# A change to a kernel

A Trainium2 kernel in raw Bass. Each change is traced through the code before it is run; then its result is given, and at the end why.

## The inputs

From the reference program:

~~~python
D_MODEL = 1024
BATCH = 1
SEQ = 256
DEPTH = 2
D_MIX = D_MODEL
D_FF = 2816
NSA_HEADS = 8
NSA_KV_GROUPS = 2
NSA_HEAD_DIM = 64
NSA_GROUP_SIZE = NSA_HEADS // NSA_KV_GROUPS
NSA_OUT = NSA_HEADS * NSA_HEAD_DIM
NSA_KV_DIM = NSA_KV_GROUPS * NSA_HEAD_DIM
CMP_BLOCK = 32
CMP_STRIDE = 16
SLC_BLOCK = 64
SLC_TOPK = 8
WINDOW = 512
Q_BLOCK = 128
POOL_WINDOWS = (2, 4, 8, 16)
POOL_GROUPS = 4
POOL_GROUP_DIM = 64
POOL_DIM = POOL_GROUPS * POOL_GROUP_DIM
GLA_HEADS = 4
GLA_KEY_DIM = 32
GLA_VAL_DIM = 64
GLA_GATE_RANK = 16
GLA_TAU = 16.0
GLA_CHUNK = 64
GLA_QK = GLA_HEADS * GLA_KEY_DIM
GLA_OUT = GLA_HEADS * GLA_VAL_DIM
IN_SPLITS = (NSA_OUT, NSA_KV_DIM, NSA_KV_DIM, NSA_KV_DIM, NSA_KV_DIM, NSA_KV_DIM, NSA_KV_DIM,
             3 * NSA_HEADS, POOL_DIM, GLA_QK, GLA_QK, GLA_OUT, GLA_GATE_RANK, GLA_OUT)
D_IN = NSA_OUT + 6 * NSA_KV_DIM + 3 * NSA_HEADS + POOL_DIM + 2 * GLA_QK + 2 * GLA_OUT + GLA_GATE_RANK
ALPHA = (2.0 * DEPTH) ** 0.25
LN_EPS = 1e-5
def setup_inputs(seed=0):
    out = dict(first_inputs(seed))
    for name, value in second_inputs(seed + 1).items():
        if name != "x":
            out[name + "_2"] = value
    return out
def setup_inputs(seed=0):
    import zlib
    import numpy as np
    out = dict(_drawn_inputs(seed))
    spreads = {}
    factors = {'cmp_pe': 3.684,
     'gla_ba': 3.363,
     'gla_norm_g': 3.501,
     'ada_b_2': 2.834,
     'ln_mix_b_2': 3.331,
     'ln_ffn_g_2': 8.388,
     'ln_ffn_b_2': 9.415,
     'mlstm_conv_b_2': 4.379,
     'mlstm_norm_w_2': 35.122,
     'mlstm_skip_2': 42.294,
     's5_lambda_re_2': 64.0,
     's5_lambda_im_2': 54.36,
     's5_b_re_2': 47.824,
     's5_b_im_2': 63.448,
     's5_c_re_2': 63.232,
     's5_c_im_2': 49.792,
     's5_log_dt_2': 40.752,
     's5_b_glu_2': 23.86,
     'ln_mix_g_2': 3.007}
    for name, (base, spread) in spreads.items():
        noise = np.random.default_rng([zlib.crc32(name.encode()), seed]).standard_normal(out[name].shape)
        drawn = base * np.exp(spread * noise) if base else spread * noise
        out[name] = __import__('jax').numpy.asarray(drawn.astype(out[name].dtype))
    for name, factor in factors.items():
        out[name] = (out[name] * factor).astype(out[name].dtype)
    return out
~~~

## The kernel

This version passes the check below. Parts that the changes do not touch are left out, as marked.

~~~python
from contextlib import ExitStack
import numpy as np
import concourse.bass as bass
from concourse import mybir
F32 = mybir.dt.float32
F32R = mybir.dt.float32r
U32 = mybir.dt.uint32
ALU = mybir.AluOpType
ACT = mybir.ActivationFunctionType
AX_X = mybir.AxisListType.X
P = 128
SEQ = 256
NT = SEQ // P
D = 1024
KD = D // P
DEPTH = 2
D_FF = 2816
CHUNK = 512
# ... lines 19 to 26 left out
HEADS, HD, GROUPS = 8, 64, 2
REP = HEADS // GROUPS
# ... lines 29 to 31 left out
GLA_H, GLA_K, GLA_V, GLA_CHUNK, GLA_TAU = 4, 32, 64, 64, 16.0
# ... lines 33 to 46 left out
SLOTS = 4
SLOT = KD * CHUNK
# ... lines 49 to 81 left out
    at, cols, start = {}, [], 0
    for name, a in parts.items():
        a = np.asarray(a, np.float32)
        at[name] = (start, a.shape[1])
# ... lines 86 to 90 left out
        self.sem, self.value = sem, 0
# ... lines 92 to 96 left out
class Events:
    def __init__(self, sem, names):
        self.sem, self.names = sem, list(names)
        self.at = {n: i + 1 for i, n in enumerate(self.names)}
        assert len(self.at) == len(self.names)
        self.made = 0
    def inc(self, name, rep=0):
        assert self.at[name] + rep * len(self.names) == self.made + 1, (name, self.names[self.made % len(self.names)])
        self.made += 1
        return self.sem, 1
    def after(self, name, rep=0):
        return self.sem, rep * len(self.names) + self.at[name]
class Panel:
    def __init__(self, slot, landed, over, before):
        self.slot, self.landed, self.over, self.before = slot, landed, over, before
class Ring:
    def __init__(self, freed):
        self.freed, self.uses, self.landed = freed, [0] * (SLOTS + 1), [[0, 0] for _ in range(SLOTS + 1)]
        self.over, self.next = [[None, None] for _ in range(SLOTS + 1)], 0
    def take(self, slot=None, dmas=1, over=None):
        if slot is None:
            slot = self.next
            self.next = (slot + 1) % SLOTS
        self.landed[slot][0] += 16 * dmas
        if over is None:
            self.uses[slot] += 1
            over = self.freed[slot], self.uses[slot]
        before, self.over[slot] = self.over[slot], [over, over]
        return Panel(slot, self.landed[slot][0], over, [b for i, b in enumerate(before) if b is not None and b not in before[:i]])
    def take_place(self, place, over):
        slot, at = divmod(place, 2)
        self.landed[slot][at] += 16
        before, self.over[slot][at] = self.over[slot][at], over
# ... lines 130 to 132 left out
        self.place, self.landed, self.before = place, landed, before
TAIL = SLOTS
# ... lines 135 to 142 left out
HALF = SLOT // 2
UPPERS = 3
STAGES = ["ffn0", "ln0", "mix0", "ln1", "ffn1", "ln2", "ffn2", "ln3", "mix1", "ln4", "ffn3", "ln5",
          "mlstm", "ln6", "ffn4", "ln7", "s5", "ln8", "moe", "ln9"]
def build_program(nc, A, out, const_at, upto=None):
    stages = STAGES if upto is None else STAGES[:STAGES.index(upto) + 1]
    with ExitStack() as ctx:
        program(nc, A, out, const_at, stages, ctx)
def program(nc, A, out, const_at, stages, ctx):
    def sb(name, shape, dt=F32):
        return ctx.enter_context(nc.sbuf_tensor(name, shape, dt))
    def sem(name):
        return ctx.enter_context(nc.semaphore(name))
    psum = ctx.enter_context(nc.psum_tensor("psum", [P, 8, 512], F32))
# ... lines 157 to 170 left out
    cols_b = sb("cols_b", [P, 110])
# ... lines 172 to 181 left out
    ada_gb = sb("ada_gb", [8, CHUNK])
    over = sb("over", [1, 1], mybir.dt.int32)
# ... lines 184 to 189 left out
    places = (("ring", [P, SLOTS, SLOT]), ("tail", [P, HALF]), ("xT", [P, KD, SEQ]), ("z", [P, NT, D]), ("arena", [P, ARENA]))
    with ExitStack() as named:
        ring, tail, xT, z, arena = (named.enter_context(nc.sbuf_tensor(n, shape, F32)) for n, shape in places)
    ring_r, tail_r, xT_r, z_r, arena_r = (sb(n + "_r", shape, F32R) for n, shape in places)
    class Carve:
        def __init__(self, start=0, end=ARENA, of=None):
            self.at, self.end, self.of = start, end, arena if of is None else of
        def take(self, *dims, parts=P):
            n = int(np.prod(dims))
            v = self.of[0:parts, self.at:self.at + n]
            self.at += n
            assert self.at <= self.end, (self.at, self.end)
            if len(dims) == 1:
                return v
            names = "abcd"[:len(dims)]
            return v.rearrange(f"p ({' '.join(names)}) -> p {' '.join(names)}", **dict(zip(names[1:], dims[1:])))
    cv = Carve()
# ... lines 207 to 223 left out
    acc_done = sem("acc_done")
# ... lines 225 to 247 left out
    mixP = Events(sem("mix_pe"), ["ga", "gqk", "pre", "gv", "gr", "q0", "q1", "kdT", "at", "kskw", "dS", "vs", "vwgl", "kcvc",
                                  "gla0", "gla1", "s0", "s1", "cmp1", "t0", "t1", "v0", "s2", "v1", "s3", "cmp2", "sc",
                                  "t2", "u", "s4", "v2", "pool1", "t3", "pool2", "v3", "s5", "pcT", "oC", "t4", "oc0",
                                  "v4", "t5", "oc1", "wo0"])
    mixA = Events(sem("mix_act"), ["ga", "abs", "ex", "ln1", "eb", "enb", "ekd", "sr", "q0", "q1", "kdT", "kskw", "vs", "vw",
                                   "gates", "sq0", "sq1", "ss_std", "e0", "e1", "pT0", "pT1", "g1", "e2", "e3", "pT2",
                                   "pc_exp", "u", "pool1", "pT3", "e4", "pool2", "pcT", "oC", "oT0", "pT4", "e5", "pT5",
                                   "oT1"])
# ... lines 256 to 261 stand in the diff
    mlP = Events(sem("ml_pe"), [f"in{j}" for j in range(9)] + ["reps"] + [f"in{j}" for j in range(9, 16)] +
                 ["gates", "v0", "v1", "gsel"] + [f"v{j}" for j in range(2, 8)] + ["F"] + [f"q{j}" for j in six] +
                 ["abc", "q6", "q7", "S0", "S1", "T0", "T1"] + [f"n{j}" for j in eight] + [f"h{i}" for i in turned] +
                 ["wo0", "wo1", "wo2"])
    mlA = Events(sem("ml_act"), ["up0", "up1", "xh0", "xh1"] + [n for j in eight for n in (f"up{j + 2}", f"in{j}")] +
# ... lines 267 to 269 left out
    mlV = Events(sem("ml_dve"), ["lo0", "xl0", "xl1", "lo1", "bd_v", "spread"] +
# ... lines 271 to 275 left out
    mlG = Events(sem("ml_pool"), ["zeros"] + [f"y{i}" for i in turned])
# ... lines 277 to 305 left out
    def s5_dve_order():
# ... lines 307 to 315 left out
        return names + ["xl0", f"y{KD - 2}", "low0", f"y{KD - 1}", "xl1", "low1", "bias_low"] + [f"low{i}" for i in range(2, 8)]
    s5P = Events(sem("s5_pe"), [f"bt{i}" for i in range(4)] + s5_pe_order() +
                 ["gate00", "gate01", "val00", "val01", "gate10", "val10", "gate11", "val11"])
    s5A = Events(sem("s5_act"), ["dt", "mag", "abs", "cos", "mag2"] + [f"bt{i}" for i in range(4)] + s5_act_order() +
                 ["ones", "bias", "up0", "up1", "up2", "gelu1", "xh1", "up3", "sig00", "sig01"] +
                 [f"up{i}" for i in range(4, 8)] + ["sig10", "sig11"])
    s5V = Events(sem("s5_dve"), ["lam_dt", "turn", "b_wide", "b_next"] + s5_dve_order())
    s5G = Events(sem("s5_pool"), ["ct_clear"] + [n for k in range(KD) for n in (f"x{2 * k}", f"x{2 * k + 1}", f"c{k}")])
    rg = Ring(ring_freed)
    PN = {}
    def plan_ffn(key):
        base = FFN_HALVES * (5 if key == "moe" else key)
        for i in range(FFN_HALVES):
            PN[key, i] = rg.take_place(PLACE_OF[i], (halves_used, base + i + 1))
        PN[key, "upper"] = [rg.take(slot, dmas=0, over=(halves_used, base + FFN_HALVES)) for slot in (3, TAIL)]
        rg.next = 2
    STRIDE = {}
    for st in stages:
        if st.startswith("ffn"):
# ... lines 335 to 340 stand in the diff
                PN["mix", l, "in", i] = rg.take(i % 3, dmas=HEADS if i == Q_PANEL else 1, over=mixP.after(PANEL_END[i], l))
            PN["mix", l, "out", 0] = rg.take(1, dmas=GROUPS + 1, over=mixP.after("wo0", l))
            PN["mix", l, "out", 1] = rg.take(2, dmas=GROUPS + 1, over=(acc_done, 1 + l))
        elif st == "mlstm":
            for i in range(8):
                PN["ml", "in", i] = rg.take(i % 3, over=mlP.after(f"in{2 * i + 1}"))
            PN["ml", "upper"] = [rg.take(slot, dmas=0, over=mlP.after("in15")) for slot in (3, TAIL)]
            rg.next = 0
            for name, slot, last_use in (("bd", 0, "q7"), ("s", 2, "h00")):
                PN["ml", "scratch_" + name] = rg.take(slot, dmas=0, over=mlP.after(last_use))
            for i, slot in enumerate((3, 0, 1, 2)):
                PN["ml", "out", i] = rg.take(slot, over=mlP.after(f"wo{i}") if i < 3 else (acc_done, 3))
        elif st == "s5":
            for name in "sx":
                PN["s5", "scratch_" + name] = rg.take(dmas=0, over=s5P.after("y7") if name == "x" else s5G.after(f"x{S5_UNITS - 1}"))
            for i in range(4):
                PN["s5", "glu", i] = rg.take(i, over=s5P.after(("gate01", "val01", "gate11", "val11")[i]))
        elif st == "moe":
            MOE_BEFORE = [list(o) for o in rg.over]
            before = [list(n) for n in rg.landed]
            plan_ffn("moe")
            STRIDE["landed"] = [[b - a for a, b in zip(was, now)] for was, now in zip(before, rg.landed)]
            for i in range(PLACES):
                sem_, n = rg.over[i // 2][i % 2]
                PN["moe", i].before = sem_, n - FFN_HALVES
    def slot_of(pn):
        return tail if pn.slot == TAIL else ring[:, pn.slot, :]
    def landed(pn):
        return ring_landed[pn.slot], pn.landed
    def landed_half(pn, e=None):
        slot, at = divmod(pn.place, 2)
        n = pn.landed if e is None else e * STRIDE["landed"][slot][at] + pn.landed
        return (ring_landed, half_landed)[at][slot], n
    def place(pn, of=None):
        slot, at = divmod(pn.place, 2)
        return (ring if of is None else of)[:, slot, at * HALF:(at + 1) * HALF]
    def panel(pn, k, w, first=0):
        return slot_of(pn)[:, first:first + k * w].rearrange("p (k w) -> p k w", w=w)
    def load_panel(sp, pn, pieces):
        for freed, n in pn.before:
            sp.wait_ge(freed, n)
        for dst, src in pieces:
            sp.dma_start(dst, src).then_inc(ring_landed[pn.slot], 16)
    def load_half(sp, pn, src, e=None):
        if pn.before is not None:
            freed, n = pn.before
            sp.wait_ge(freed, n if e is None else e * FFN_HALVES + n)
# ... lines 388 to 418 left out
    def mix_params_sp(sp):
        def load(dst, src):
            load_param(sp, mix_params_landed, NMIX, dst, src)
        ada_b = A["ada_b_2"].rearrange("l (v r n) -> l v r n", v=6, n=CHUNK)
# ... lines 423 to 442 left out
    def columns_act(act):
        act.wait_ge(param_cols, 4)
        act.copy(cols_a[:, :], psum[:, 0, 0:120]).then_inc(param_ready, 1)
        act.copy(cols_b[:, :], psum[:, 1, 0:110]).then_inc(param_ready, 1)
        act.copy(lam[:, :], psum[:, 2, 0:96]).then_inc(param_ready, 1)
        act.copy(pe_col[:, :, :], psum[:, 3, 0:4 * CMP_BLOCK].rearrange("p (v j) -> p v j", v=4)).then_inc(param_ready, 1)
        act.wait_ge(param_ready, 4)
        act.activation(cond[:, :], cols_b[:, 96:104], ACT.Silu).then_inc(param_ready, 1)
# ... lines 451 to 486 left out
    def copy_xT_act(act, q, t):
        for b in range(2):
# ... lines 489 to 492 left out
            act.copy(dst, psum[:, i, :].rearrange("p (k n) -> p k n", k=4)).then_inc(xT_ready, 1)
# ... lines 494 to 511 left out
    def split_xT_dve(dve, q, t):
        for b in range(2):
# ... lines 514 to 516 left out
            dve.tensor_tensor(xT_r[:, part[0], part[1]], psum[:, i, :].rearrange("p (k n) -> p k n", k=4),
                              xh[:, t, part[0], :], ALU.subtract).then_inc(xl_ready, 1)
    def split_u_act(act, n, t):
        act.wait_ge(xT_ready, 4 * (7 if n == 0 else 9) + 2 * (t + 1))
        act.copy(xh[:, t, :, :], xT[:, :, t * P:(t + 1) * P]).then_inc(xh_ready, 1)
    def split_u_dve(dve, n, t):
        part = slice(t * P, (t + 1) * P)
        dve.wait_ge(xh_ready, NT * n + t + 1)
        dve.tensor_tensor(xT_r[:, :, part], xT[:, :, part], xh[:, t, :, :], ALU.subtract).then_inc(xl_ready, 2)
# ... lines 526 to 605 left out
    cv = Carve(of=arena_r)
    hT = cv.take(FT, SEQ)
    hTl = cv.take(FT, SEQ)
    cv = Carve(cv.at)
# ... lines 610 to 614 left out
    cv = Carve(ada_w_end - 2 * HALF)
# ... lines 616 to 622 left out
    xh = z_r[:, :, :].rearrange("p t (k n) -> p t k n", k=KD)
    upper = [ring_r[:, 3, 0:HALF], ring_r[:, 3, HALF:], tail_r[:, :]]
    cv = Carve(of=arena_r)
# ... lines 626 to 629 left out
    cv = Carve(cv.at)
    pick = cv.take(NT, P)
    spread = cv.take(NT, P)
    cv = Carve(cv.at, of=arena_r)
# ... lines 634 to 637 left out
    class Pass:
# ... lines 639 to 658 left out
        def before(self, g, lag=2):
# ... lines 660 to 682 left out
    def ffn_pe(pe, r):
# ... lines 684 to 689 left out
        def half_up(i):
            kind, c, j = half_of(i)
            low = place(PN[key, i], ring_r)
# ... lines 693 to 697 left out
            low = low.rearrange("p (k n) -> p k n", n=w)
# ... lines 699 to 753 left out
        def last_halves():
            q = [q for q in FFN_OF if FFN_OF[q] == r.n][0]
            last = range(FFN_HALVES - UPPERS, FFN_HALVES)
            for t in range(tiles):
                for i in last:
# ... lines 759 to 762 left out
                    low = place(PN[key, i], ring_r).rearrange("p (f n) -> p f n", n=D)
# ... lines 764 to 774 left out
        def half_down(i):
            f0 = half_of(i)[1]
            low = place(PN[key, i], ring_r)
            pe.wait_ge(lower_ready, r.halves + (i + 1))
            up_ = upper[i % UPPERS].rearrange("p (f n) -> p f n", n=D)
            low = low.rearrange("p (f n) -> p f n", n=D)
# ... lines 781 to 856 left out
    def upper_act(act, r, i):
        act.wait_ge(*landed_half(PN[r.key, i], r.e))
        before = PN[r.key, "upper"][i // 2].before if r.e is None and i < UPPERS else []
# ... lines 860 to 864 left out
        act.copy(upper[i % UPPERS], place(PN[r.key, i])).then_inc(upper_ready, 1)
    def lower_dve(dve, r, i):
        raw, low = place(PN[r.key, i]), place(PN[r.key, i], ring_r)
        dve.wait_ge(upper_ready, r.halves + (i + 1))
        dve.tensor_tensor(low, raw, upper[i % UPPERS], ALU.subtract).then_inc(lower_ready, 1)
# ... lines 870 to 912 left out
    def ffn_dve(dve, step, r):
        tiles = r.tiles
        def hidden(c):
# ... lines 916 to 918 left out
            for t in range(tiles):
                g = tiles * c + t
                v = r.before(g)
                if v is not None:
# ... lines 923 to 926 left out
        def lower_h(c):
            nf = CHUNKS[c][1] // P
            for t in range(tiles):
                part = slice(4 * c, 4 * c + nf), slice(t * P, (t + 1) * P)
                dve.wait_ge(hT_ready, r.first + (tiles * c + t + 1))
                dve.tensor_tensor(r.hTl[:, part[0], part[1]],
                                  r.banks(c, t)[0][:, 0:nf * P].rearrange("p (f n) -> p f n", f=nf),
                                  r.hT[:, part[0], part[1]], ALU.subtract).then_inc(hL_ready, 1)
        has_mod = r.n is not None and r.n < 4
        for i in range(FFN_HALVES):
            if i == UP_HALVES - 1 and r.e is None:
                lower_h(NC - 2)
            if i + 2 < FFN_HALVES:
                if i > 0 or r.n is None:
                    lower_dve(dve, r, i + 2)
            elif r.e is not None:
                with dve.If(r.e < EXPERTS - 1):
                    lower_dve(dve, r.next(), i + 2 - FFN_HALVES)
            if i - 1 in GATE_END and GATE_END[i - 1] > 0 or i == UP_HALVES + 1:
                c = GATE_END[i - 1] - 1 if i - 1 in GATE_END else NC - 1
                if i != UP_HALVES - 1 or r.e is not None:
# ... lines 948 to 971 left out
    def ada(dve, step, n, c, j):
# ... lines 973 to 978 left out
        sums = ada_acc[:, j * (CHUNK // 2):(j + 1) * (CHUNK // 2)]
# ... lines 980 to 990 left out
    def mod_out(dve, n, c, sums):
# ... lines 992 to 1000 left out
        else:
            bias = cols_b[:, l * 48 + a * 4:l * 48 + a * 4 + 4]
            dve.scalar_tensor_tensor(mod_col[:, l, v, part * 4:part * 4 + 4], sums[:, 0:4],
                                     1.0 if v in (1, 4) else 0.0, bias, ALU.add, ALU.add).then_inc(mod_ready, 1)
    def load_ada(pool, i):
        l, a = divmod(i, 12)
        for j in range(2):
            if i > 0:
                pool.wait_ge(ada_ready, 2 * i - 1 + j)
            c0 = a * CHUNK + j * (CHUNK // 2)
            pool.dma_start(ada_w[:, j, :, :], rows(A["ada_w_2"][l])[:, :, c0:c0 + CHUNK // 2]).then_inc(ada_landed[j], 16)
    def gate_pool(pool, n):
        for c in range(NC):
# ... lines 1014 to 1020 left out
            if v in (2, 5):
                j = 2 * (2 * l + v // 3) + part
                pool.wait_ge(mod_ready, i + 1)
                pool.dma_start(gate_dram[j // 2:j // 2 + 1, part * CHUNK:(part + 1) * CHUNK],
                               gate_row[0:1, j % 2, :]).then_inc(gate_stored, 16)
    cv = Carve()
    qT = cv.take(REP, SEQ)
    kT = cv.take(2, SEQ)
    vv = cv.take(2, NT, P)
    gates = cv.take(NT, 3 * HEADS)
    zc = cv.take(2, 2, SEQ)
    g1 = cv.take(2, CMP_STRIDE)
    g1rep = cv.take(HEADS, CMP_STRIDE)
# ... lines 1034 to 1039 stand in the diff
    sr = cv.take(NT, GLA_H * GLA_V)
    gl_min, gl_abs, gl_b, gl_eb, gl_enb, gl_ekd = (cv.take(SEQ) for _ in range(6))
    gl_q, gl_k, gl_kd = (cv.take(SEQ) for _ in range(3))
    kdT = cv.take(NT, P)
    s_blk = cv.take(4, GLA_H * GLA_V)
# ... lines 1045 to 1048 left out
    oC = cv.take(NT, GLA_H * GLA_V)
    pooledT = cv.take(2, SEQ)
    pT = cv.take(2, 2 * CHUNK)
    p_sb = cv.take(2, 2 * CHUNK)
    pc = cv.take(NT, HEADS, CMP_STRIDE)
    pc_max = cv.take(NT * HEADS)
    pc_sum = cv.take(NT * HEADS)
    pcT = cv.take(NT, P)
    nmax = cv.take(6, HEADS)
    rsum = cv.take(6, HEADS)
    o_w = cv.take(6, HEADS)
# ... lines 1060 to 1067 stand in the diff
        w = rows(A["w_in"][l])
        for i, (c0, n) in enumerate(IN_PANELS):
            if i == 3:
                pn = PN["mix", l, "w1"]
                dst = slot_of(pn).rearrange("p (v j o) -> p v j o", v=2, o=HD)
                load_panel(sp, pn, [(dst[d * HD:(d + 1) * HD, v], A["cmp_w1"][l, v].rearrange("(j d) o -> d j o", d=HD))
                                    for v in range(2) for d in range(2)])
            pn = PN["mix", l, "in", i]
            if i == Q_PANEL:
                dst = panel(pn, KD, n).rearrange("p k (r g d) -> p k r g d", r=REP, g=GROUPS)
                src = w[:, :, 0:n].rearrange("p k (g r d) -> p k g r d", g=GROUPS, r=REP)
                load_panel(sp, pn, [(dst[:, :, r, g, :], src[:, :, g, r, :]) for r in range(REP) for g in range(GROUPS)])
            else:
                load_panel(sp, pn, [(panel(pn, KD, n), w[:, :, c0:c0 + n])])
        for i in range(2):
            pn = PN["mix", l, "out", i]
            cols = slice(i * CHUNK, (i + 1) * CHUNK)
            attended = A["w_out"][l][0:NSA, cols].rearrange("(g r d) n -> g d r n", g=GROUPS, r=REP)
            dst = panel(pn, KD, CHUNK)
            load_panel(sp, pn, [(dst[g * HD:(g + 1) * HD, 0:REP, :], attended[g]) for g in range(GROUPS)] +
                       [(dst[:, REP:KD, :], rows(A["w_out"][l])[:, REP:KD, cols])])
# ... lines 1089 to 1093 left out
    def mix_acc(t):
        first = 0 if t == 0 else 6
        return psum[:, first:first + 2, :].rearrange("p b n -> p (b n)")
    def mix_pe(pe, l, q):
        def features(dst, i, first, m):
            w = IN_PANELS[i][1]
            pe.wait_ge(*landed(pn[i]))
            for k in range(KD):
                mm = pe.matmul(dst, panel(pn[i], KD, w)[:, k, first:first + m], xT[:, k, :], start=k == 0, stop=k == KD - 1)
            return mm
        def tokens(dst, i, first, m, t):
            w = IN_PANELS[i][1]
            pe.wait_ge(*landed(pn[i]))
            for k in range(KD):
                mm = pe.matmul(dst, xT[:, k, t * P:(t + 1) * P], panel(pn[i], KD, w)[:, k, first:first + m],
# ... lines 1109 to 1126 left out
        def turn_p(i):
            t, b, r0, nr, nk, at = unit(i)
            pe.wait_ge(*mixV.after(f"p{i}", l))
            for g in range(GROUPS):
                for j in range(nr):
                    for kt in range(t + 1):
                        from_, to = g * CHUNK + j * nk + kt * P, kt * nr * P + j * P
                        mm = pe.transpose(bank(at + g)[:, to:to + P], p_sb[:, i % 2, from_:from_ + P], ident)
            mm.then_inc(*mixP.inc(f"t{i}", l))
        def values(i):
# ... lines 1137 to 1140 left out
            for kt in range(t + 1):
                for g in range(GROUPS):
                    from_ = g * CHUNK + kt * nr * P
                    mm = pe.matmul(bank(1 + 2 * t)[group_rows(g), cols], vv[:, b, kt, g * HD:(g + 1) * HD],
                                   pT[:, i % 2, from_:from_ + nr * P], start=i == 0, stop=True, skip_group_check=True)
            return mm
        def compressed(t):
            for r in range(REP):
                mm = pe.matmul(bank(1 + 2 * t)[:, r * P:(r + 1) * P], vblk[:, r, :, :].rearrange("p g d -> p (g d)"),
# ... lines 1150 to 1161 stand in the diff
        pe.wait_ge(xT_ready, 4 * q + 2)
        tokens(half(4, 0), 0, 256, 256, 0)
        tokens(half(5, 0), 1, 16, 256, 0)
        turn_x(pe, q, 1)
        wait_xT(pe, q)
# ... lines 1167 to 1173 left out
        for r in range(REP):
# ... lines 1175 to 1193 left out
        for n, dst in enumerate((half(5, 1), half(4, 0), half(5, 0))):
# ... lines 1195 to 1222 left out
        w1 = PN["mix", l, "w1"]
        pe.wait_ge(*landed(w1))
# ... lines 1225 to 1248 left out
        pe.wait_ge(*mixV.after("oC1", l))
        tokens(half(3, 0), 5, 0, 256, 0)
        pe.wait_ge(*mixV.after("vblk", l))
        for t in range(NT):
            for r in range(REP):
                for g in range(GROUPS):
                    at = (0 if g else SEQ) + (t * REP + r) * CMP_STRIDE
# ... lines 1256 to 1280 left out
        mm.then_inc(*mixP.inc("pool2", l))
# ... lines 1282 to 1288 left out
        for t in range(NT):
            for j in range(2):
                mm = pe.transpose(bank(2)[:, (2 * t + j) * P:(2 * t + j + 1) * P], oC[:, t, j * P:(j + 1) * P], ident)
        mm.then_inc(*mixP.inc("oC", l))
        turn_p(4)
        compressed(0)
        pe.wait_ge(*mixA.after("oT0", l))
# ... lines 1296 to 1302 left out
        pe.wait_ge(*mixA.after("oT1", l))
        mixed(1, 0, range(KD)).then_inc(*mixP.inc("wo0", l))
        mixed(1, 1, range(KD)).then_inc(acc_done, 1)
    def mix_act(act, step, l):
        act.wait_ge(*mixP.after("ga", l))
        act.copy(gaT[0:16, :], bank(0)[0:16, 0:SEQ]).then_inc(*mixA.inc("ga", l))
# ... lines 1309 to 1321 left out
        for i in range(2):
            act.wait_ge(*mixP.after(f"q{i}", l))
            act.mul(qT[:, 2 * i:2 * i + 2, :], bank(6 + i).rearrange("p (r n) -> p r n", r=2), HD ** -0.5)\
               .then_inc(*mixA.inc(f"q{i}", l))
        act.wait_ge(*mixP.after("kdT", l))
        act.copy(kdT[:, :, :], bank(5)[:, 0:256].rearrange("p (t c) -> p t c", t=NT)).then_inc(*mixA.inc("kdT", l))
        act.wait_ge(*mixP.after("kskw", l))
        act.copy(kT[:, :, :], bank(6).rearrange("p (b n) -> p b n", b=2)).then_inc(*mixA.inc("kskw", l))
        act.wait_ge(*mixP.after("vs", l))
        act.copy(vv[:, 0], bank(7)[:, 0:256].rearrange("p (t d) -> p t d", t=NT)).then_inc(*mixA.inc("vs", l))
        act.wait_ge(*mixP.after("vwgl", l))
        vwgl = bank(0).rearrange("p (t c) -> p t c", t=NT)
        act.copy(vv[:, 1], vwgl[:, :, 0:P]).then_inc(*mixA.inc("vw", l))
# ... lines 1335 to 1350 left out
        def copy_p(i):
            at = 4 + 2 * (i % 2)
            act.wait_ge(*mixP.after(f"t{i}", l))
            if i >= 2:
                act.wait_ge(*mixP.after(f"v{i - 2}", l))
# ... lines 1356 to 1372 stand in the diff
        act.activation(pc[:, :, :, :], pc[:, :, :, :], ACT.Exp).then_inc(*mixA.inc("pc_exp", l))
        act.wait_ge(*mixP.after("u", l))
        act.copy(u_sb[:, :, :], bank(3).rearrange("p (t c) -> p t c", t=NT)).then_inc(*mixA.inc("u", l))
# ... lines 1376 to 1393 stand in the diff
    def mix_dve(dve, step, l):
        def link(ins):
            ins.then_inc(*step.one())
            dve.wait_ge(*step.now())
        dve.wait_ge(mix_params_landed, NMIX[0])
# ... lines 1399 to 1401 left out
        dve.tensor_scalar(gl_min, bank(0)[:, SEQ:2 * SEQ], cols_b[:, 108 + l:109 + l], None, ALU.add)\
# ... lines 1403 to 1405 left out
        link(dve.scalar_tensor_tensor(gl_min, gl_min, 0.0, gl_abs, ALU.min, ALU.subtract))
# ... lines 1407 to 1409 left out
        dve.tensor_tensor(gl_ekd.rearrange("p (n c) -> p n c", c=GLA_CHUNK),
                          b4[:, :, GLA_CHUNK - 1:GLA_CHUNK].to_broadcast([P, 4, GLA_CHUNK]), b4, ALU.subtract)\
# ... lines 1412 to 1427 left out
        for n, (of, first) in enumerate(((5, SEQ), (4, 0), (5, 0))):
            for hh in range(GLA_H):
                part, cols = slice(hh * GLA_K, (hh + 1) * GLA_K), slice(hh * GLA_V, (hh + 1) * GLA_V)
                dS = bank(of)[part, first:first + SEQ][:, cols]
# ... lines 1432 to 1470 left out
        def copy_p(i):
# ... lines 1472 to 1474 left out
            dve.tensor_copy(pT[:, i % 2, CHUNK:2 * CHUNK], bank(5 + 2 * (i % 2))).then_inc(*mixV.inc(f"pT{i}", l))
# ... lines 1476 to 1480 left out
        for t in range(NT):
            link(dve.tensor_tensor(oC[:, t, :].rearrange("p (h d) -> p h d", d=GLA_V),
                                   bank(1 + 2 * t)[:, 0:256].rearrange("p (h d) -> p h d", d=GLA_V),
                                   ss[:, t, :].unsqueeze(2).to_broadcast([P, GLA_H, GLA_V]), ALU.mult))
            dve.tensor_tensor(oC[:, t, :], oC[:, t, :], sr[:, t, :], ALU.mult).then_inc(*mixV.inc(f"oC{t}", l))
        probs(0)
        probs(1)
# ... lines 1488 to 1493 stand in the diff
        largest(3)
        dve.wait_ge(*mixP.after("cmp2", l))
        dve.tensor_copy(kcT, bank(0)[:, 64:64 + CMP_STRIDE]).then_inc(*mixV.inc("kcT", l))
        dve.tensor_tensor(vblk[:, :, :, :].rearrange("p r g d -> p g r d"),
                          bank(0)[:, P:2 * P].rearrange("p (g d) -> p g d", g=GROUPS).unsqueeze(2)
# ... lines 1499 to 1504 stand in the diff
            first = 0 if g else SEQ
            ins = dve.tensor_tensor(
                pc[:, :, g * REP:(g + 1) * REP, :],
                bank(2 * g)[:, first:first + P].rearrange("p (t r n) -> p t r n", t=NT, r=REP),
                const("cmp_bias").rearrange("p (t n) -> p t n", t=NT).unsqueeze(2).to_broadcast([P, NT, REP, CMP_STRIDE]),
# ... lines 1510 to 1514 left out
        dve.tensor_tensor(pcf, pcf, pc_max.unsqueeze(2).to_broadcast([P, NT * HEADS, CMP_STRIDE]), ALU.subtract)\
# ... lines 1516 to 1524 left out
        link(dve.reciprocal(pc_sum, pc_sum))
        each = pc_sum.rearrange("p (t g r) -> p t g r", t=NT, g=GROUPS)
        link(dve.tensor_tensor(each, each, gate[:, :, 0, :, :], ALU.mult))
        dve.tensor_tensor(pcf, pcf, pc_sum.unsqueeze(2).to_broadcast([P, NT * HEADS, CMP_STRIDE]), ALU.mult)\
# ... lines 1529 to 1539 stand in the diff
        pool.wait_ge(mix_params_landed, NMIX[0])
        pool.tensor_copy(mask_r, const("causal"))
        pool.tensor_copy(ident_r, ident)
        pool.memset(g1[:, :, :], 0.0).then_inc(*mixG.inc("zeros", l))
        pool.wait_ge(*mixA.after("sr", l))
        pool.tensor_tensor(sr[:, :, :], sr[:, :, :], gla_norm[:, l, :].unsqueeze(1).to_broadcast([P, NT, GLA_H * GLA_V]),
                           ALU.mult).then_inc(*mixG.inc("sr", l))
    cv = Carve()
# ... lines 1548 to 1585 left out
    def mlstm_sp(sp):
        w = rows(A["mlstm_w_in_2"][0])
        for i in range(8):
            pn = PN["ml", "in", i]
            load_panel(sp, pn, [(panel(pn, KD, CHUNK), w[:, :, i * CHUNK:(i + 1) * CHUNK])])
        for i in range(4):
            pn = PN["ml", "out", i]
            load_panel(sp, pn, [(panel(pn, 4, D), rows(A["mlstm_w_out_2"][0])[:, 4 * i:4 * i + 4, :])])
    ml_upper = [ring_r[:, 3, c0:c0 + HALF].rearrange("p (k n) -> p k n", k=KD) for c0 in (0, HALF)]
    ml_xh = tail_r[:, :].rearrange("p (k n) -> p k n", k=KD)
    def ml_half(j, of=None):
        w = (ring if of is None else of)[:, PN["ml", "in", j // 2].slot, :].rearrange("p (k n) -> p k n", k=KD)
        return w[:, :, (j % 2) * 2 * P:(j % 2 + 1) * 2 * P]
    def ml_upper_act(act, j):
        if j % 2 == 0:
            act.wait_ge(*landed(PN["ml", "in", j // 2]))
        if j < 2:
            for b in PN["ml", "upper"][0].before:
# ... lines 1604 to 1606 left out
        act.copy(ml_upper[j % 2], ml_half(j)).then_inc(*mlA.inc(f"up{j}"))
    def ml_lower_dve(dve, j):
        dve.wait_ge(*mlA.after(f"up{j}"))
        dve.tensor_tensor(ml_half(j, ring_r), ml_half(j), ml_upper[j % 2], ALU.subtract).then_inc(*mlV.inc(f"lo{j}"))
    def ml_split_act(act):
        act.wait_ge(xT_ready, 4 * (6 + 1))
        for b in PN["ml", "upper"][1].before:
            act.wait_ge(*b)
        for b in range(2):
            part = slice(4 * b, 4 * b + 4)
            act.copy(ml_xh[:, part, :], xT[:, part, :]).then_inc(*mlA.inc(f"xh{b}"))
    def ml_split_dve(dve):
        for b in range(2):
            part = slice(4 * b, 4 * b + 4)
            dve.wait_ge(*mlA.after(f"xh{b}"))
            dve.tensor_tensor(xT_r[:, part, :], xT[:, part, :], ml_xh[:, part, :], ALU.subtract)\
               .then_inc(*mlV.inc(f"xl{b}"))
    def mlstm_pe(pe):
# ... lines 1625 to 1640 left out
        for j in range(2 * NP2):
            dst = fill_bank(f"in{j}")
            pe.wait_ge(*mlV.after(f"lo{j}"))
            low = ml_half(j, ring_r)
            for i in range(2):
                cols, dst_i = slice(i * P, (i + 1) * P), dst[:, i * SEQ:(i + 1) * SEQ]
                for k in range(KD):
                    if j == 0 and i == 0 and k % 4 == 0:
                        pe.wait_ge(*mlA.after(f"xh{k // 4}"))
                    pe.matmul(dst_i, low[:, k, cols], ml_xh[:, k, :], start=k == 0, stop=False)
                    pe.matmul(dst_i, ml_upper[j % 2][:, k, cols], ml_xh[:, k, :], start=False, stop=False)
                for k in range(KD):
                    if j == 0 and i == 0 and k % 4 == 0:
                        pe.wait_ge(*mlV.after(f"xl{k // 4}"))
                    mm = pe.matmul(dst_i, ml_upper[j % 2][:, k, cols], xT_r[:, k, :], start=False, stop=k == KD - 1)
# ... lines 1656 to 1739 left out
        def mixed_out(t, i):
            pn = PN["ml", "out", i]
            pe.wait_ge(*landed(pn))
# ... lines 1743 to 1762 left out
        mixed_out(1, 3).then_inc(acc_done, 1)
    def mlstm_act(act, step):
# ... lines 1765 to 1768 left out
        for j in range(NP2):
            ml_upper_act(act, j + 2)
            act.copy(xm[:, 2 * j:2 * j + 2, :], out_of(j, f"in{j}", j)).then_inc(*mlA.inc(f"in{j}"))
# ... lines 1772 to 1781 left out
        act.copy(gate_parts, bank(4)[:, 0:SEQ]).then_inc(*mlA.inc("parts"))
# ... lines 1783 to 1788 left out
        for j in range(NP2):
            act.copy(ml_q[:, 2 * j:2 * j + 2, :], out_of(j, f"q{j}", j)).then_inc(*mlA.inc(f"q{j}"))
# ... lines 1791 to 1798 left out
        for t in range(NT):
            act.wait_ge(*mlP.after(f"T{t}"))
            act.copy(sdT[t], ml_turned(t)).then_inc(*mlA.inc(f"T{t}"))
# ... lines 1802 to 1965 left out
    cv = Carve()
    rot = cv.take(2, 2, QUAD, PAIRS)
    glu_xh = Carve(cv.at, of=arena_r).take(KD, SEQ)
    cv = Carve(2 * HALF)
# ... lines 1970 to 1990 left out
    cv = Carve(ada_w_end)
    lam_dt, turn, l_mag, l_sin, l_cos, l_abs, l_kr, l_ki, l_den, l_t1, l_t2, l_mag2, l_lr, l_kr2, l_ki2 = (
        cv.take(S5_T) for _ in range(15))
# ... lines 1994 to 2009 left out
    def s5_discrete_dve(dve, step):
# ... lines 2011 to 2017 left out
        dve.tensor_tensor(turn, l_t1, l_t2, ALU.subtract).then_inc(*s5V.inc("turn"))
# ... lines 2019 to 2050 left out
        ins = dve.tensor_tensor(wide[:, part, :, :, :], b_t1.unsqueeze(2).to_broadcast([P, S5_T, 2, S5_H]), own, ALU.mult)
# ... lines 2052 to 2069 left out
    def s5_sp(sp):
        sp.wait_ge(halves_used, 5 * FFN_HALVES)
        for i, part in enumerate(("re", "im")):
            src = A[f"s5_c_{part}_2"][0].rearrange("(t g) h p -> (g h) t p", g=KD)
            for copy in range(2):
                sp.dma_start(c_nat[:, i, :, copy * S5_P:(copy + 1) * S5_P], src).then_inc(c_landed, 16)
# ... lines 2076 to 2083 left out
    def s5_pool(pool, step):
# ... lines 2085 to 2089 left out
        for n in range(S5_UNITS):
# ... lines 2091 to 2105 left out
            pool.tensor_tensor(after[:, 1:3], after[:, 1:3], c_part, ALU.subtract).then_inc(*s5G.inc(f"c{k}"))
    def s5_act(act, step):
# ... lines 2108 to 2146 left out
        def copy_kernel(k):
            act.wait_ge(*s5P.after(f"kb{k}"))
            act.copy(kernel_0[:, k % 2, :], bank(7)[:, SEQ:SEQ + P]).then_inc(*s5A.inc(f"kc{k}"))
# ... lines 2150 to 2170 left out
        act.copy(glu_ones, ones[0:1, :]).then_inc(*s5A.inc("ones"))
        act.wait_ge(bias_landed, 16)
        act.copy(bias_hi, z_row[0:1, :]).then_inc(*s5A.inc("bias"))
# ... lines 2174 to 2185 left out
    def gelu(act, half):
# ... lines 2187 to 2189 left out
        act.activation(xT[:, part, :], xT[:, part, :], ACT.Gelu_apprx_tanh).then_inc(*s5A.inc(f"gelu{half}"))
        act.wait_ge(*s5A.after(f"gelu{half}"))
        act.copy(glu_xh[:, part, :], xT[:, part, :]).then_inc(*s5A.inc(f"xh{half}"))
# ... lines 2193 to 2197 left out
    def glu_upper_act(act, i, freed):
        if freed is not None:
            act.wait_ge(*freed)
        act.wait_ge(*landed(PN["s5", "glu", i // 2]))
        act.copy(glu_high(i), glu_place(i, ring)).then_inc(*s5A.inc(f"up{i}"))
    def glu_lower_dve(dve, i):
        dve.wait_ge(*s5A.after(f"up{i}"))
        dve.tensor_tensor(glu_place(i, ring_r), glu_place(i, ring), glu_high(i), ALU.subtract).then_inc(*s5V.inc(f"low{i}"))
# ... lines 2206 to 2209 left out
    def s5_dve(dve, step):
# ... lines 2211 to 2218 left out
        def angle(k):
            dve.wait_ge(*s5A.after(f"phase{k}"))
            dve.scalar_tensor_tensor(phase, whole, ROUND, phase, ALU.subtract, ALU.subtract).then_inc(*s5V.inc(f"angle{k}"))
# ... lines 2222 to 2226 left out
        for n in range(S5_UNITS):
# ... lines 2228 to 2238 left out
            dve.tensor_tensor(bu[:, 0], cosines[:, 1], bu[:, 0], ALU.subtract).then_inc(*s5V.inc(f"in{n}"))
# ... lines 2240 to 2252 left out
        def low_x(half):
            part = slice(KD // 2 * half, KD // 2 * (half + 1))
            dve.wait_ge(*s5A.after(f"xh{half}"))
            dve.tensor_tensor(xT_r[:, part, :], xT[:, part, :], glu_xh[:, part, :], ALU.subtract).then_inc(*s5V.inc(f"xl{half}"))
# ... lines 2257 to 2263 left out
        dve.tensor_tensor(bias_low, z_row[0:1, :], bias_hi, ALU.subtract).then_inc(*s5V.inc("bias_low"))
# ... lines 2265 to 2300 left out
    def s5_pe(pe):
# ... lines 2302 to 2373 left out
        def value(p, t, half, x_low, w_low, first=False):
            of = xT_r if x_low else glu_xh
# ... lines 2376 to 2406 left out
        for p, tiles in ((1, (0, 1)), (2, (0,)), (3, (0,)), (2, (1,)), (3, (1,))):
            for t in tiles:
# ... lines 2409 to 2412 left out
                for half in range(2):
                    pe.wait_ge(*s5V.after(f"low{2 * p + half}"))
# ... lines 2415 to 2440 left out
    def route_dve(dve, step):
# ... lines 2442 to 2464 left out
        dve.tensor_tensor(r_e, r_v2, r_v1, ALU.subtract).then_inc(routed, 1)
# ... lines 2466 to 2472 left out
        dve.tensor_scalar(over[:, :], r_total[0:1, 0, :], float(P), None, ALU.is_gt).then_inc(over_ready, 1)
# ... lines 2474 to 2528 left out
    def gathered_act(act, e, parts=(0, 1)):
        for part in parts:
            act.wait_ge(xu_ready, 2 * e + part + 1)
            act.copy(xg[:, 4 * part:4 * part + 4, :], xu[:, 4 * part:4 * part + 4, :]).then_inc(xgh_ready, 1)
    def gathered_lower_dve(dve, e, parts=(0, 1)):
        for part in parts:
            ks = slice(4 * part, 4 * part + 4)
# ... lines 2536 to 2554 left out
    def lower_y_dve(dve, e, half):
        cols = slice(half * 512, (half + 1) * 512)
        dve.wait_ge(half_copied, 2 * e + (half + 1))
        dve.tensor_tensor(y_low[:, cols], acc(0, half), y_part[:, cols], ALU.subtract).then_inc(half_lowered, 1)
# ... lines 2559 to 2564 left out
    def copy_spread(act, e):
        act.wait_ge(spread_turned, e + 1)
        act.copy(scatter, bank(6)[:, 0:NT * P]).then_inc(spread_copied, 1)
# ... lines 2568 to 2574 left out
    def expert_act(act, e):
        r = Pass("moe", 1, e)
        ffn_act(act, r)
        for half in range(2):
            act.wait_ge(*((half_done, e + 1) if half == 0 else (halves_used, r.halves + FFN_HALVES)))
            act.copy(y_part[:, half * 512:(half + 1) * 512], acc(0, half)).then_inc(half_copied, 1)
# ... lines 2581 to 2662 left out
        for st, earlier, later in zip(stages, [""] + stages, stages[1:] + [""]):
# ... lines 2664 to 2732 left out
        for st, earlier, later in zip(stages, [""] + stages, stages[1:] + [""]):
# ... lines 2734 to 2803 left out
        for st, earlier, later in zip(stages, [""] + stages, stages[1:] + [""]):
# ... lines 2805 to 2857 left out
~~~

## The check

Each version is built for the chip and then run in the instruction-level simulator with its race detector on. The run must end, and the outputs must be finite and agree with the reference within bounds. A version can fail by a data race, a semaphore race, a deadlock, NaN or inf, wrong values, a read of memory that it has not written, or a refusal by the build. The simulator fills memory that was never written with NaN and refuses most reads of bytes that still belong to an earlier tile.

## Change 1, to the kernel above

~~~diff
--- before.py
+++ after.py
@@ -256,6 +256,9 @@
     mixV = Events(sem("mix_dve"), ["gqk", "gl_v", "gl_b", "gl_dd", "gv", "gl_kd", "at", "s_blk", "zc", "ss", "m0", "m1", "oC0",
                                    "oC1", "p0", "p1", "pT0", "pT1", "m2", "g1rep", "m3", "kcT", "vblk", "p2", "pc_bias",
                                    "pc_sub", "pT2", "p3", "pc", "m4", "pT3", "p4", "m5", "pT4", "p5", "pT5"])
+    outH = Events(sem("mix_out_high"), [f"w{i}" for i in range(4)])
+    outL = Events(sem("mix_out_low"), [f"w{i}" for i in range(4)])
+    mixedL = Events(sem("mix_mixed_low"), ["pool2", "oC", "oT0", "oT1"])
     mixG = Events(sem("mix_pool"), ["zeros", "sr"])
     eight = range(8)
     turned = [f"{t}{i}" for t in range(NT) for i in range(4)]
@@ -335,6 +338,7 @@
             plan_ffn(int(st[3:]))
         elif st.startswith("mix"):
             l = int(st[3:])
+            PN["mix", l, "upper"] = rg.take(TAIL, dmas=0, over=(acc_done, 1 + l))
             for i in range(len(IN_PANELS)):
                 if i == 3:
                     PN["mix", l, "w1"] = rg.take(3, dmas=4, over=mixP.after("cmp1", l))
@@ -1034,6 +1038,7 @@
     kcT = cv.take(CMP_STRIDE)
     vblk = cv.take(REP, GROUPS, HD)
     u_sb = cv.take(NT, 256)
+    out_at = cv.at
     gqk = cv.take(2, SEQ)
     gv = cv.take(NT, GLA_H * GLA_V)
     gaT = cv.take(SEQ)
@@ -1060,8 +1065,25 @@
     cv = Carve(cv.at, of=arena_r)
     mask_r = cv.take(2 * P)
     ident_r = cv.take(P)
-    oT = xT
     UNITS = [(0, 0, 0, REP), (0, 1, 0, REP)] + [(1, b, r, 2) for b in range(2) for r in (0, 2)]
+    out_upper = [arena_r[:, out_at + j * HALF:out_at + (j + 1) * HALF].rearrange("p (k n) -> p k n", n=CHUNK) for j in range(3)] + \
+                [tail_r[:, :].rearrange("p (k n) -> p k n", n=CHUNK)]
+    def out_half(l, j, of=None):
+        slot = (ring if of is None else of)[:, PN["mix", l, "out", j // 2].slot, (j % 2) * HALF:(j % 2 + 1) * HALF]
+        return slot.rearrange("p (k n) -> p k n", n=CHUNK)
+    def out_high_act(act, l, j):
+        act.wait_ge(*landed(PN["mix", l, "out", j // 2]))
+        if j < 3:
+            act.wait_ge(*mixP.after("gla1", l))
+            act.wait_ge(*mixV.after("oC1", l))
+        else:
+            for b in PN["mix", l, "upper"].before:
+                act.wait_ge(*b)
+            act.wait_ge(*mixP.after("u", l))
+        act.copy(out_upper[j], out_half(l, j)).then_inc(*outH.inc(f"w{j}", l))
+    def out_low_dve(dve, l, j):
+        dve.wait_ge(*outH.after(f"w{j}", l))
+        dve.tensor_tensor(out_half(l, j, ring_r), out_half(l, j), out_upper[j], ALU.subtract).then_inc(*outL.inc(f"w{j}", l))
     def bank(i):
         return psum[:, i, :]
     def mix_sp(sp, l):
@@ -1150,12 +1172,18 @@
                                pcT[:, t, :], start=False, stop=True, skip_group_check=True)
             mm.then_inc(*mixP.inc(f"oc{t}", l))
         def mixed(t, i, ks):
-            po = PN["mix", l, "out", i]
-            if ks[0] == 0:
-                pe.wait_ge(*landed(po))
+            dst = mix_acc(t)[:, i * CHUNK:(i + 1) * CHUNK]
+            if (t, i) == (0, 0):
+                pe.wait_ge(*mixedL.after("pool2", l))
+            pe.wait_ge(*outL.after(f"w{2 * i + ks[-1] // 4}", l))
             for k in ks:
-                mm = pe.matmul(mix_acc(t)[:, i * CHUNK:(i + 1) * CHUNK], oT[:, k, t * P:(t + 1) * P],
-                               panel(po, KD, CHUNK)[:, k, :], start=k == 0, stop=k == KD - 1)
+                high, low = out_upper[2 * i + k // 4][:, k % 4, :], out_half(l, 2 * i + k // 4, ring_r)[:, k % 4, :]
+                pe.matmul(dst, xh[:, t, k, :], high, start=k == 0, stop=False)
+                pe.matmul(dst, xh[:, t, k, :], low, start=False, stop=False)
+            pe.wait_ge(*mixedL.after(f"oT{t}", l))
+            for k in ks:
+                mm = pe.matmul(dst, xT_r[:, k, t * P:(t + 1) * P], out_upper[2 * i + k // 4][:, k % 4, :],
+                               start=False, stop=k == KD - 1)
             return mm
         pn = [PN["mix", l, "in", i] for i in range(len(IN_PANELS))]
         pe.wait_ge(mix_params_landed, NMIX[0])
@@ -1356,17 +1384,19 @@
             act.copy(pT[:, i % 2, 0:CHUNK], bank(at)).then_inc(*mixA.inc(f"pT{i}", l))
         def copy_o(t):
             act.wait_ge(*mixP.after(f"oc{t}", l))
-            act.copy(oT[:, 0:REP, t * P:(t + 1) * P], bank(1 + 2 * t).rearrange("p (r n) -> p r n", r=REP))\
+            act.copy(xh[:, t, 0:REP, :], bank(1 + 2 * t).rearrange("p (r n) -> p r n", r=REP))\
                .then_inc(*mixA.inc(f"oT{t}", l))
         exps(0)
         exps(1)
         copy_p(0)
         copy_p(1)
+        out_high_act(act, l, 0)
         act.wait_ge(*mixP.after("cmp1", l))
         act.wait_ge(*mixG.after("zeros", l))
         act.activation(g1[:, :, 0:N_CMP], bank(0)[:, 0:2 * CMP_STRIDE].rearrange("p (v n) -> p v n", v=2)[:, :, 0:N_CMP],
                        ACT.Gelu_apprx_tanh).then_inc(*mixA.inc("g1", l))
         exps(2)
+        out_high_act(act, l, 1)
         exps(3)
         copy_p(2)
         act.wait_ge(*mixV.after("pc_sub", l))
@@ -1376,18 +1406,20 @@
         act.wait_ge(*mixP.after("pool1", l))
         act.copy(pooledT[:, :, :], bank(0).rearrange("p (i n) -> p i n", i=2)).then_inc(*mixA.inc("pool1", l))
         copy_p(3)
+        out_high_act(act, l, 2)
         exps(4)
         act.wait_ge(*mixP.after("pool2", l))
         for i in range(2):
-            ins = act.mul(oT[:, 4 + i, :], bank(0)[:, i * SEQ:(i + 1) * SEQ], cols_b[:, 104 + 2 * l + i:105 + 2 * l + i])
+            ins = act.mul(xh[:, :, 4 + i, :], bank(0)[:, i * SEQ:(i + 1) * SEQ].rearrange("p (t n) -> p t n", t=NT), cols_b[:, 104 + 2 * l + i:105 + 2 * l + i])
         ins.then_inc(*mixA.inc("pool2", l))
         act.wait_ge(*mixP.after("pcT", l))
         act.copy(pcT[:, :, :], bank(2)[:, 0:256].rearrange("p (t c) -> p t c", t=NT)).then_inc(*mixA.inc("pcT", l))
         act.wait_ge(*mixP.after("oC", l))
-        act.copy(oT[:, 6:8, :].rearrange("p j (t n) -> p t j n", t=NT), bank(2).rearrange("p (t j n) -> p t j n", t=NT, j=2))\
+        act.copy(xh[:, :, 6:8, :], bank(2).rearrange("p (t j n) -> p t j n", t=NT, j=2))\
            .then_inc(*mixA.inc("oC", l))
         copy_o(0)
         copy_p(4)
+        out_high_act(act, l, 3)
         exps(5)
         copy_p(5)
         copy_o(1)
@@ -1488,6 +1520,7 @@
         copy_p(0)
         copy_p(1)
         largest(2)
+        out_low_dve(dve, l, 0)
         dve.wait_ge(*mixA.after("g1", l))
         dve.tensor_copy(g1rep[:, :, :], g1[:, 1, :].unsqueeze(1).to_broadcast([P, HEADS, CMP_STRIDE]))\
            .then_inc(*mixV.inc("g1rep", l))
@@ -1499,6 +1532,7 @@
                           .to_broadcast([P, GROUPS, REP, HD]),
                           const("head_rows").rearrange("p (g r) -> p g r", g=GROUPS).unsqueeze(3)
                           .to_broadcast([P, GROUPS, REP, HD]), ALU.mult).then_inc(*mixV.inc("vblk", l))
+        out_low_dve(dve, l, 1)
         probs(2)
         dve.wait_ge(*mixP.after("sc", l))
         for g in range(GROUPS):
@@ -1529,11 +1563,29 @@
            .then_inc(*mixV.inc("pc", l))
         largest(4)
         copy_p(3)
+        out_low_dve(dve, l, 2)
         probs(4)
         largest(5)
+        dve.wait_ge(*mixA.after("pool2", l))
+        for i in range(2):
+            ins = dve.scalar_tensor_tensor(xT_r[:, 4 + i, :].rearrange("p (t n) -> p t n", t=NT),
+                                           bank(0)[:, i * SEQ:(i + 1) * SEQ].rearrange("p (t n) -> p t n", t=NT),
+                                           cols_b[:, 104 + 2 * l + i:105 + 2 * l + i], xh[:, :, 4 + i, :], ALU.mult, ALU.subtract)
+        ins.then_inc(*mixedL.inc("pool2", l))
+        dve.wait_ge(*mixA.after("oC", l))
+        dve.tensor_tensor(xT_r[:, 6:8, :].rearrange("p j (t n) -> p t j n", t=NT),
+                          bank(2).rearrange("p (t j n) -> p t j n", t=NT, j=2), xh[:, :, 6:8, :], ALU.subtract)\
+           .then_inc(*mixedL.inc("oC", l))
+        def low_o(t):
+            dve.wait_ge(*mixA.after(f"oT{t}", l))
+            dve.tensor_tensor(xT_r[:, 0:REP, t * P:(t + 1) * P], bank(1 + 2 * t).rearrange("p (r n) -> p r n", r=REP),
+                              xh[:, t, 0:REP, :], ALU.subtract).then_inc(*mixedL.inc(f"oT{t}", l))
+        low_o(0)
         copy_p(4)
         probs(5)
+        out_low_dve(dve, l, 3)
         copy_p(5)
+        low_o(1)
     def mix_pool(pool, step, l):
         pool.memset(s_blk[:, :, :], 0.0)
         pool.memset(at_sb[:, :, :, :], 0.0)
~~~

### Trace

**Step 1. Hunks in diff order.**
- 256: three semaphores. `outH` and `outL` have 4 events per layer, `mixedL` has 4.
- 335: `PN["mix", l, "upper"]` takes TAIL with no DMA, freed by `(acc_done, 1 + l)`.
- 1034: `out_at = cv.at`, a mark after `u_sb`.
- 1060: `oT = xT` goes. `out_upper` is three HALF blocks of `arena_r` plus `tail_r`. New helpers are `out_half`, `out_high_act`, `out_low_dve`.
- 1150: `mixed` becomes three products in F32R: high·high, high·low, low·high.
- 1356, 1376: ACT writes high parts into `xh` (`z_r`), and four weight-high copies are inserted.
- 1488, 1499, 1529: DVE gets four weight-low subtractions and the activation lows into `xT_r`, read from banks 0, 2, 1 and 3.

**Step 2. Which arena bytes do the three upper blocks cover?** HALF is 8·512/2 = 2048 floats. Up to the mark: qT 1024, kT 512, vv 512, gates 48, zc 1024, g1 32, g1rep 128, kcT 16, vblk 512, u_sb 512, so `out_at` is 4320. The blocks cover 6144 floats, to 10464.
- Block 0: gqk 512, gv 512, gaT 256, sr 512, gl_min 256 = 2048.
- Block 1: five gl arrays 1280 plus gl_q, gl_k, gl_kd 768 = 2048.
- Block 2: kdT 256, s_blk 1024, then 768 floats of lines 1045 to 1048, which are left out.

`at_sb` is not in the printed carve, so it is evidently declared there; whether those lines hold 768 floats before `oC` cannot be settled from the print.

**Step 3. Are those names dead when ACT overwrites them?** `out_high_act` for j < 3 waits `mixP.after("gla1", l)` and `mixV.after("oC1", l)`. Matmul operands of the gated attention are finished at gla1. `sr` is last read by `dve.tensor_tensor(oC[:, t, :], oC[:, t, :], sr[:, t, :]...)`, whose t = 1 trip increments oC1. The Pool write of `sr` precedes that read. These two waits close the printed names.

**Step 4. Weight slots.** Out panel 0 is in slot 1 and panel 1 in slot 2, three DMAs each. `landed` waits for the whole panel count, so no partial DMA count is used. ACT reads the raw half, increments `outH`; DVE waits `outH.after` and subtracts in place, increments `outL`; PE waits `outL`. For `range(KD)`, `ks[-1] // 4` is 1, so i = 0 waits w1 and i = 1 waits w3. In layer 0 those are values 2 and 4; in layer 1, 6 and 8. Lower events come earlier from the same DVE queue. Slot 1 is released by wo0, on the last `mixed(1, 0)` matmul, and slot 2 by acc_done.

**Step 5. The tail.** For mix0, `before` is ffn0's `(halves_used, base + FFN_HALVES)`, and block 3 waits on it. The next ffn's `rg.take(TAIL, ...)` then collects `(acc_done, 1 + l)`, and `upper_act` takes `PN[r.key, "upper"][i // 2].before` for i = 2. The chain holds both ways.

**Step 6. Does bank 0 get overwritten under the new DVE read?** DVE waits `mixA.after("pool2", l)`, so ACT's read is over first and the two never share the bank. PE writes bank 0 next in `mixed(0, 0)`, which waits `mixedL.after("pool2", l)`. Events between pool2 and there are v3, s5, pcT, oC, t4, oc0; the printed ones use banks 1 to 7.

**Step 7. Banks 1, 2, 3.** Bank 1 belongs to oc0 and is also `mixed(0, 1)`'s target. The high matmuls of a call precede its `oT` wait, so could they hit bank 1 before `low_o(0)` has read it? `mixed(0, 0)` ends with `mixedL.after("oT0", l)`, and PE handles its waits in order, so a following `mixed(0, 1)` is safe. The calls for t = 0 are in lines 1296 to 1302, left out. Bank 2's low read precedes oT0 on DVE. Bank 3's read is covered by oT1, waited on in `mixed(1, 0)`. The targets for t = 1 are banks 6 and 7, whose pT5 copies precede oc1.

**Step 8. xT and xh overwrites.** `xT_r` is written by DVE only after mixA pool2, which followed mixP pool2, after PE's u reads of `xT`. `xh[:, t]` equals `z[:, t]`. Its rows are read by PE until the last `mixed` call of that t. Could a following layer norm write z[:, 0] while `mixed(0, 1)` still reads it? The end of t = 1 is signalled by acc_done; any signal for t = 0, and the norm itself, are left out. A signal after both halves of t = 0 would be safe, because the view splits by t.

**Step 9. Deadlock, run along the queues.**
- w0: ACT has passed t1, which follows cmp1 on PE. DVE waits w0 after largest(2), and ACT needs nothing later from DVE for it.
- w1: ACT issues it after exps(2), which needs m2, already made.
- w2: ACT has passed u; DVE has finished copy_p(3). Then exps(4) feeds probs(4).
- pool2, oC, oT0: PE needs p4 for t4, then oc0. DVE made p4 before waiting on oT0.
- w3: ACT needs t4 and the landed panel. DVE reaches it after probs(5), which needs e5, and `exps(5)` follows w3 on ACT. DVE's wait for w3 comes later, so no cycle.
- t5 needs p5, made before out_low(3); copy_p(5) and low_o(1) follow.

Even if `mixed(0, 1)` stands before t5, w3 does not depend on t5.

**Step 10. Event order.** The builder asserts the order of `inc`. ACT makes w0 to w3, DVE makes w0 to w3, and `mixedL` is made as pool2, oC, oT0, oT1. All agree with the name lists, each from one engine. Existing mixA and mixV sequences are unchanged.

**Step 11. Operands and values.** `scalar_tensor_tensor` has one PSUM input (bank 0), a [P, 1] scalar and one SBUF input. The Trainium skill allows VectorE at most one PSUM tensor input, and this meets it. The low is bank·scale − high, the residual of ACT's `mul`. All operands start at partition 0. Matmul operands are F32R views written through F32R views. The start flag is on the high product at k = 0 and the stop on the low product at k = 7: one group per bank. Only low·low is dropped, which is tiny. Shapes: xh[:, :, 4 + i, :] is [P, 2, 128], as is the rearranged bank. `xh` replaces every printed use of `oT`.

**Step 12. Weighing.** No printed line gives a fault. The riskiest new access is DVE's second read of bank 0, closed by `pe.wait_ge(*mixedL.after("pool2", l))`; the arena overwrite is closed by the gla1 and oC1 waits. What remains open lies in hidden lines: the size at 1045 to 1048 and the norm's first write of z. The forecast is a pass.

Verdict before the run: it passes the check (chance of passing: 79 in 100).

### Result

The version passed the check.

## Why change 1 passed

A near version failed with a data race:

~~~text
PsumBankConflict: PSUM bank conflict (core 0): PE WRITE(psum) and the earlier DVE READ(psum) both use PSUM bank 0, partitions 0-31, and nothing orders them: the earlier instruction is DVE instruction #262 and engine PE is only synchronized with DVE instructions through #259.
[cut]
~~~

From that version to this one:

~~~diff
--- before.py
+++ after.py
@@ -1174,4 +1174,6 @@
         def mixed(t, i, ks):
             dst = mix_acc(t)[:, i * CHUNK:(i + 1) * CHUNK]
+            if (t, i) == (0, 0):
+                pe.wait_ge(*mixedL.after("pool2", l))
             pe.wait_ge(*outL.after(f"w{2 * i + ks[-1] // 4}", l))
             for k in ks:
~~~

The easiest place to break is PSUM bank 0. After ACT has read the pool2 product there, DVE now reads it again, in the `scalar_tensor_tensor` that forms `xT_r[:, 4 + i, :]` and increments `mixedL` at pool2, while PE reuses that bank as `mix_acc(0)`'s first half.

The neighbouring waits do not cover this. `mixed` waits `outL` w1 for a full-range call with i = 0, but DVE issues that weight low earlier, before `probs(2)`. The `mixV` p4 that `turn_p(4)` waits for is also made before the reads. `mixA` oT0 is an ACT event that no printed line ties to these reads. The wait on `mixedL` oT0 would be late enough, yet it stands after the high-part products, which have already written the bank.

So `if (t, i) == (0, 0): pe.wait_ge(*mixedL.after("pool2", l))` is what orders the first write. The near version differs only in lacking it, and failed with PE writing bank 0 after DVE #262 while synchronized through #259. The message names only `psum` and the bank, not the code lines: #262 is likely one of the two pool2 reads, and #259 likely the p4 increment.

The deciding rule, engines kept apart per bank and quadrant, is in the message and in the Trainium skill's PSUM page, which describes an unarbitrated collision on the chip (not run).

The trace in hindsight. The forecast was right. Step 6 decided it: it asked whether bank 0 is overwritten under the new DVE read and closed it with `mixedL.after("pool2", l)`, the very line the near version lacks. Recounting gives 4320 for `out_at` and 10464 for the end of the upper blocks, as step 2 has them. Step 12's "DVE's second read of bank 0" is loose: DVE already reads that bank for `gl_min`, `kcT`, `vblk` and `pc`, and what is new is a second read of the pool2 product, after ACT's.

Among the steps resting on left-out lines: step 2 on the 768 floats before `oC`, where `at_sb` is a guess; step 3 on the gated attention's matmuls; step 5 on the waits in `upper_act`; steps 6 and 7 on the calls for t = 0 and on unprinted bank uses; step 8 on when the norm writes z; step 9 on the bodies of `exps`, `probs` and `largest`. The pass settles these doubts for the simulated run, not for the chip.

To carry over. When a second engine is given a new read of a PSUM bank that PE later reuses, check that a wait that covers that read stands before PE's first write to the bank, not merely before its last products.
